# A change to a kernel

A Trainium2 kernel in raw Bass. Each change is traced through the code before it is run; then its result is given, and at the end why.

## The inputs

From the reference program:

~~~python
D_MODEL = 2048
BATCH = 1
SEQ = 512
DEPTH = 1
CHUNK = 64
Q_BLOCK = 128
N_MIXERS = 3
N_HEADS = 4
HEAD_DIM = 256
ATTN_WIDTH = N_HEADS * HEAD_DIM
DIFF_QK_DIM = HEAD_DIM // 2
D_FF = -(-8 * D_MODEL // (3 * 256)) * 256
RMS_EPS = 1e-6
DIFF_EPS = 1e-5
ALIBI_MAX_EXP = 8.0
HI = lax.Precision.HIGHEST
kernel_name = "chunk_causal_hybrid_fox_stickbreak_diffattn"
_drawn_inputs = setup_inputs
def setup_inputs(seed: int = 0) -> dict:
    key = jax.random.key(seed)
    keys = jax.random.split(key, 20)
    D, H, A = D_MODEL, N_HEADS, ATTN_WIDTH
    n_fox = len(range(0, DEPTH, N_MIXERS))
    n_sb = len(range(1, DEPTH, N_MIXERS))
    n_diff = len(range(2, DEPTH, N_MIXERS))
    def nrm(i, shape, scale):
        return jax.random.normal(keys[i], shape, jnp.float32) * scale
    return {
        "x": nrm(0, (BATCH, SEQ, D), 1.0),
        "norm_mix": 1.0 + nrm(1, (DEPTH, D), 0.02),
        "fox_w_in": nrm(2, (n_fox, D, 3 * A + H), D ** -0.5),
        "fox_b_f": 2.0 + nrm(3, (n_fox, H), 0.5),
        "fox_w_out": nrm(4, (n_fox, A, D), A ** -0.5),
        "sb_w_in": nrm(5, (n_sb, D, 3 * A), D ** -0.5),
        "sb_w_out": nrm(6, (n_sb, A, D), A ** -0.5),
        "diff_w_in": nrm(7, (n_diff, D, 3 * A), D ** -0.5),
        "diff_lambda_q1": nrm(8, (n_diff, DIFF_QK_DIM), 0.1),
        "diff_lambda_k1": nrm(9, (n_diff, DIFF_QK_DIM), 0.1),
        "diff_lambda_q2": nrm(10, (n_diff, DIFF_QK_DIM), 0.1),
        "diff_lambda_k2": nrm(11, (n_diff, DIFF_QK_DIM), 0.1),
        "diff_subln": 1.0 + nrm(12, (n_diff, HEAD_DIM), 0.02),
        "diff_w_out": nrm(13, (n_diff, A, D), A ** -0.5),
        "norm_ffn": 1.0 + nrm(14, (DEPTH, D), 0.02),
        "ffn_w_gate_up": nrm(15, (DEPTH, D, 2 * D_FF), D ** -0.5),
        "ffn_w_down": nrm(16, (DEPTH, D_FF, D), D_FF ** -0.5),
        "final_norm": 1.0 + nrm(17, (D,), 0.02),
    }
def setup_inputs(seed=0):
    import zlib
    import numpy as np
    out = dict(_drawn_inputs(seed))
    spreads = {}
    factors = {'norm_mix': 4.331, 'norm_ffn': 4.0, 'final_norm': 2.822}
    for name, (base, spread) in spreads.items():
        noise = np.random.default_rng([zlib.crc32(name.encode()), seed]).standard_normal(out[name].shape)
        drawn = base * np.exp(spread * noise) if base else spread * noise
        out[name] = __import__('jax').numpy.asarray(drawn.astype(out[name].dtype))
    for name, factor in factors.items():
        out[name] = (out[name] * factor).astype(out[name].dtype)
    return out
~~~

## The kernel

This version passes the check below. Parts that the changes do not touch are left out, as marked.

~~~python
from contextlib import ExitStack
import concourse.bass as bass
from concourse import mybir
F32 = mybir.dt.float32
F32R = mybir.dt.float32r
ALU = mybir.AluOpType
ACT = mybir.ActivationFunctionType
AX = mybir.AxisListType.X
P = 128
SLAB = 2048
RAW = 3
RING = 2
BANK = 512
RMS_EPS = 1e-6
FLT_MAX = 3.4028234e38
QK, VV = 4, 2
PER_HEAD = QK + VV
PASSES = ((0, 0), (0, 1), (1, 0))
class At:
    def __init__(self, off, per=0, i=0):
        assert per % (RAW * RING) == 0
        self.off, self.per, self.i = off, per, i
        self.raw, self.ring = off % RAW, off % RING
    def count(self, more=0):
        return self.per * self.i + (self.off + more)
    def landed(self):
        return (16 * (self.per // RAW)) * self.i + 16 * (self.off // RAW + 1)
    def plus(self, j):
        return At(self.off + j, self.per, self.i)
HALF = 256
# ... lines 31 to 44 left out
        self.first = 8 + 7 * self.nth if r is None else 7 * u
# ... lines 46 to 78 left out
    def count(self, e):
        return counted(SEVENS, SEVENS, self.r, 7 * self.j + self.step(e))
# ... lines 81 to 100 left out
def fox_layer(nc, x, norm_mix, w_in, b_f, w_out, norm_ffn, w_gu, w_down, norm_out, out):
    _, S, D = x.shape
    H = b_f.shape[1]
    A = w_out.shape[1]
    HD = A // H
    F = w_down.shape[1]
    NT, ND = S // P, D // P
# ... lines 108 to 114 stand in the diff
    SCALE = HD ** -0.5
    FIRST_WO = PER_HEAD * H
    FIRST_FFN = FIRST_WO + 2 * NC
# ... lines 118 to 127 left out
    w_in_v = w_in.rearrange("a (c p) n -> p (a c) n", p=P)
# ... lines 129 to 134 left out
    with ExitStack() as ctx:
        def sb(name, shape, dt=F32):
            return ctx.enter_context(nc.sbuf_tensor(name, shape, dt))
        def sem(name):
            return ctx.enter_context(nc.semaphore(name))
        def f32(ap):
            return ap.bitcast(F32)
# ... lines 142 to 155 left out
        hT_both = sb("hT", [P, 2, ND, S], F32R)
        split_both = sb("split", [P, 2, RING, SLAB], F32R)
        hT = [hT_both[:, part, :, :] for part in range(2)]
        split = [split_both[:, part, :, :] for part in range(2)]
        raw = sb("raw", [P, RAW, SLAB])
# ... lines 161 to 178 left out
        xres = xres_flat[:].rearrange("p (t d) -> p t d", d=D)
# ... lines 180 to 182 left out
        vT = sb("vT", [P, NH, S])
        decay_h = sb("decay_h", [P, S], F32R)
        tmp = sb("tmp", [P, 4, BANK])
# ... lines 186 to 188 left out
        wf = sb("wf", [P, ND, H])
        rows = sb("rows", [P, H, 4])
        row_of = sb("row_of", [P, 8])
        head_of = sb("head_of", [P, H])
        bf_all = sb("bf_all", [P, H])
        bf = sb("bf", [P, 1])
# ... lines 195 to 203 stand in the diff
        var = sb("var", [P, NT])
        rstd = sb("rstd", [P, NT])
        warm = f32(decay_s[:])
        ps = ctx.enter_context(nc.psum_tensor("ps", [P, 8, BANK], F32))
        PROJ = (0, 1)
        PVB = (2, 3)
        GATE = PVB[0]
# ... lines 211 to 219 stand in the diff
                                        for t in (hT_both, oT_both, split_both))
        s3_flat = s3_both[:, :].rearrange("p (n a) -> p n a", n=2)
        A11, A12, A21, A22 = (halves(hT_flat, at * SLAB) for at in range(4))
        S1, S2 = halves(oT_flat, 0), halves(oT_flat, SLAB)
        S3, S4 = halves(s3_flat, 0), halves(split_flat, SLAB)
        SEVEN = ((A11, 0), (S1, 1), (S2, 0), (A12, 3), (S3, 0), (S4, 2), (A22, 0))
# ... lines 226 to 271 left out
        DOWN_SEVEN = ((0, 0, 0, 1), (1, 1, 1, 1), (0, 0, 1, -1), (1, 0, 1, 1), (0, 1, 1, -1), (2, 0, 0, 1), (0, 1, 0, 1))
        def y_pair(dn, e):
            _, half, second, _ = DOWN_SEVEN[e]
# ... lines 275 to 278 left out
        LAST_UNIT = Unit(GROUPS - 2, G - 1)
        x_in = [sem(f"x_in{i}") for i in range(NT)]
        gain_in = sem("gain_in")
        wf_in = sem("wf_in")
        bf_in = sem("bf_in")
        raw_in = [sem(f"raw_in{i}") for i in range(RAW)]
        part_in = [sem(f"part_in{i}") for i in range(6)]
        out_done = sem("out_done")
        hi_ready = sem("hi_ready")
        lo_ready = sem("lo_ready")
        slab_used = sem("slab_used")
        const_set = sem("const_set")
        sq_done = sem("sq_done")
        stat = sem("stat")
# ... lines 293 to 300 stand in the diff
        h_turned = sem("h_turned")
        hT_hi = sem("hT_hi")
        hT_done = sem("hT_done")
        pad_hi = sem("pad_hi")
        pad_lo = sem("pad_lo")
        warmed = sem("warmed")
        f_done = sem("f_done")
        gate_v = sem("gate_v")
# ... lines 309 to 312 left out
        v_taken = sem("v_taken")
# ... lines 314 to 363 left out
        d_seeded = sem("d_seeded")
        block = ctx.enter_context(nc.Block())
        def tmp_row(tb):
# ... lines 367 to 395 stand in the diff
                eng.wait_ge(slab_used, at.per * at.i + (n + 1))
            elif n < FIRST_FFN:
                cb, second = divmod(n - FIRST_WO, 2)
                if second:
                    eng.wait_ge(y_done, NT * (cb + 1))
                else:
                    eng.wait_ge(slab_used, FIRST_WO + cb + 1)
            else:
                eng.wait_ge(slab_used, FIRST_WO + NC + (n - FIRST_FFN) + 1)
        def slab(halves, at, part, tile, cols):
            return halves[part][:, at.ring, tile * cols:(tile + 1) * cols]
        @block.sync
        def _(sp):
            def load(at, view, source, first=False):
                if not first:
                    sp.wait_ge(lo_ready, at.count(1 - RAW))
# ... lines 412 to 434 stand in the diff
                a = At(FIRST_WO + j)
                cb, kt = j // 2, (j % 2) * (NK // 2)
                load(a, tile_of(a, BANK), w_out_v[:, kt:kt + NK // 2, cb * BANK:(cb + 1) * BANK])
            for j in range(2):
                load(At(FIRST_FFN + j), tile_of(At(FIRST_FFN + j), P), w_gu_v[:, :, j * F:j * F + P])
            def load_part(r, name, i):
                n, _ = place(r, name, i)
                if name == "plain":
                    up, second, u = i % 4 >= 2, i % 2, 1 + i // 4
                else:
                    up, second, u = name in ("B12", "B22"), name in ("B21", "B22"), i
# ... lines 446 to 557 left out
            for tb in range(NT):
                for q, ready, count in ((2, out_act, 1), (0, out_act, 2), (1, out_dve, 1), (3, out_dve, 2)):
                    sp.wait_ge(ready, 2 * tb + count)
                    sp.dma_start(out_v[:, tb, q * BANK:(q + 1) * BANK], y(tb, q)).then_inc(out_done, 16)
            sp.wait_ge(out_done, 16 * NT * NC)
# ... lines 563 to 573 stand in the diff
            nc.gpsimd.affine_select(out=bound[:], in_=bound[:], compare_op=ALU.is_ge, fill=-FLT_MAX, base=0,
                                    pattern=[[-1, P]], channel_multiplier=1).then_inc(const_set, 1)
            nc.gpsimd.affine_select(out=rows[:], in_=rows[:], compare_op=ALU.not_equal, fill=1.0, base=0,
                                    pattern=[[-32, H], [-1, 4]], channel_multiplier=1).then_inc(const_set, 1)
# ... lines 578 to 583 left out
            for norm in range(2):
                for tb in range(NT):
# ... lines 586 to 589 left out
                    else:
                        pool.wait_ge(sq_done, NT + NT * NC * norm - NT + tb + 1)
                        step(nc.gpsimd.tensor_tensor(out=pairs[:], in0=sumsq[:, tb, 0:2], in1=sumsq[:, tb, 2:4],
                                                     op=ALU.add))
                        step(nc.gpsimd.tensor_tensor(out=v1, in0=pairs[:, 0:1], in1=pairs[:, 1:2], op=ALU.add))
                        total = v1
# ... lines 596 to 608 stand in the diff
                x1, x2 = (slot(place(at.r, name, at.u)[0]) for name in (into, other))
                nc.gpsimd.tensor_tensor(out=turn_of[:], in0=half[:], in1=half[:], op=ALU.add).then_inc(part_turns, 1)
                pool.dma_start(x1, x2, accum_op=ALU.add).then_inc(done, 16)
# ... lines 612 to 682 left out
                sum_of_two(tb)
            for first in (0, 2):
                mean_of_three(first)
# ... lines 686 to 692 stand in the diff
                act.wait_ge(raw_in[at.raw], at.landed())
# ... lines 694 to 712 stand in the diff
                    nc.scalar.activation(tmp_row(tb), ps[:, SC[tb], 0:(tb + 1) * P], ACT.Exp,
                                         bias=negmax[:, tb:tb + 1],
                                         accum_out=rowsum[:, tb:tb + 1]).then_inc(exp_done, 1)
# ... lines 716 to 721 left out
            def take_pT(h):
                for b in range(PT_BANKS):
                    act.wait_ge(pt_done, PT_BANKS * h + (b + 1))
                    nc.scalar.activation(pT[0][:, b * BANK:b * BANK + pt_cols[b]], ps[:, SC[b], 0:pt_cols[b]],
                                         ACT.Copy).then_inc(pt_hi, 1)
            def take_o(h):
                for d in range(NH):
# ... lines 729 to 735 stand in the diff
                fresh = before is None
                if not fresh:
                    split_hi(at.plus(1))
                    softmax(before)
# ... lines 740 to 749 left out
                take_qk(h, at, 2)
                split_hi(at.plus(4))
                if not fresh:
# ... lines 753 to 765 stand in the diff
                act.wait_ge(gate_s, 2)
                nc.scalar.activation(tmp[:, 3, :], tmp[:, 2, :], ACT.Ln, bias=1.0).then_inc(gate_s, 1)
            def square_x(tb):
                act.wait_ge(x_in[tb], 16)
                if tb >= 2:
                    act.wait_ge(sq_done, tb - 1)
# ... lines 772 to 796 stand in the diff
            with act.Fori(1, H) as h:
                head(At(0, PER_HEAD, h), h, before=h - 1)
            wo = At(FIRST_WO)
# ... lines 800 to 815 left out
            for cb in range(NC - 1):
# ... lines 817 to 820 left out
                if cb < NC - 2:
                    split_hi(wo.plus(2 * cb + 4))
            last = NC - 1
            def square_last(tb):
# ... lines 825 to 838 stand in the diff
            def scale_out(tb, cb):
                act.wait_ge(rstd_ready, NT * 2 + tb + 1)
                act.wait_ge(weighted, (0 if cb else NT) + tb + 1)
                nc.scalar.activation(y(tb, cb), y(tb, cb), ACT.Copy,
                                     scale=rstd[:, tb:tb + 1]).then_inc(out_act, 1)
# ... lines 844 to 1055 left out
        @block.vector
        def _(dve):
            def split_lo(at):
# ... lines 1059 to 1079 stand in the diff
            def softmax(h):
                for tb in range(NT):
                    dve.wait_ge(s_done, NT * h + (tb + 1))
# ... lines 1083 to 1099 left out
            def take_pT(h):
                for b in range(PT_BANKS):
                    at = slice(b * BANK, b * BANK + pt_cols[b])
                    dve.wait_ge(pt_hi, PT_BANKS * h + (b + 1))
                    nc.vector.tensor_tensor(pT[1][:, at], ps[:, SC[b], 0:pt_cols[b]], f32(pT[0][:, at]),
                                            ALU.subtract).then_inc(pt_ready, 1)
            def take_o(h):
                for d in range(NH):
# ... lines 1108 to 1114 stand in the diff
                                               ALU.mult, ALU.subtract).then_inc(qk_done, 1)
            def head(at, h, head_col, before=None):
                fresh = before is None
# ... lines 1118 to 1124 stand in the diff
                nc.vector.tensor_scalar(decay_h[:], f32(decay_s[:]), head_col, None,
# ... lines 1126 to 1155 stand in the diff
            dve.wait_ge(stat, 2)
            nc.vector.tensor_scalar(row_of[:, 6:8], row_of[:, 2:4], -1.0, None, ALU.mult).then_inc(stat, 1)
            nc.vector.tensor_tensor(row_of[:, 4:5], row_of[:, 0:1], row_of[:, 1:2], ALU.add).then_inc(stat, 1)
            nc.vector.tensor_tensor(row_of[:, 5:6], row_of[:, 2:3], row_of[:, 3:4], ALU.add).then_inc(stat, 1)
            z, soft, logs, cum, mixed = tmp[:, 0, :], tmp[:, 3, :], tmp[:, 1, :], tmp[:, 2, :], tmp[:, 3, :]
# ... lines 1161 to 1165 left out
            def gate_sums():
                def by_part(t):
                    return t.rearrange("p (n t) -> p n t", n=2)
                dve.wait_ge(f_done, 1)
                nc.vector.tensor_copy(by_part(logs), ps[:, GATE:GATE + 2, HALF:S]).then_inc(gate_v, 1)
                dve.wait_ge(gate_v, 1)
                nc.vector.tensor_tensor(by_part(cum), ps[:, GATE:GATE + 2, 0:HALF], by_part(logs),
                                        ALU.add).then_inc(gate_v, 1)
# ... lines 1174 to 1205 stand in the diff
            wo = At(FIRST_WO)
            split_lo(wo.plus(1))
            softmax(H - 1)
# ... lines 1209 to 1211 left out
            def add(count, cb, bank, tb):
# ... lines 1213 to 1216 left out
            for cb in range(NC - 1):
# ... lines 1218 to 1221 left out
                if cb < NC - 2:
                    split_lo(wo.plus(2 * cb + 4))
            cb = NC - 1
            dve.wait_ge(x_in[cb], 32)
# ... lines 1226 to 1244 stand in the diff
                for cb in (1, 3):
                    nc.vector.scalar_tensor_tensor(y(tb, cb), y(tb, cb), rstd[:, tb:tb + 1],
                                                   gain_out[:, cb * BANK:(cb + 1) * BANK],
                                                   ALU.mult, ALU.mult).then_inc(out_dve, 1)
# ... lines 1249 to 1455 left out
            def fourth_piece(i):
# ... lines 1457 to 1461 left out
                step(into, into, f32(S2[0][:, c]), ALU.add)
                dve.wait_ge(s_sum, 24 + 3 * i + 2)
                step(into, into, f32(S2[1][:, c]), ALU.add)
# ... lines 1465 to 1471 stand in the diff
            sum_piece(1)
            sum_piece(2)
            named_lo(None, 2, "plain", 2)
# ... lines 1475 to 1513 left out
        def _(pe):
            def products(bank, stationary, moving, tiles, first=True, last=True):
                for t in tiles:
                    for sp, mp in PASSES:
                        ins = nc.tensor.matmul(bank, stationary(sp, t), moving(mp, t),
# ... lines 1519 to 1540 stand in the diff
                pe.wait_ge(qk_done, QK * h + QK)
                for tb in range(NT):
                    t, keys = slice(tb * P, (tb + 1) * P), (tb + 1) * P
                    bank = ps[:, SC[tb], 0:keys]
# ... lines 1545 to 1548 left out
            def turn_v(h):
                pe.wait_ge(v_taken, VV * h + VV)
                for b in range(2):
                    for tb in (2 * b, 2 * b + 1):
                        for d in range(NH):
                            col = (tb % 2) * HD + d * P
                            ins = nc.tensor.transpose(ps[:, PVB[b], col:col + P], vT[:, d, tb * P:(tb + 1) * P],
# ... lines 1556 to 1577 left out
            def head(at, h, before=None):
# ... lines 1579 to 1590 left out
                for j in range(3, PER_HEAD):
                    pe.wait_ge(qk_done, QK * h + (j - 1))
                    project(at.plus(j), PROJ[j % 2]).then_inc(slab_used, 1)
            def stay_warm(n, bank=PROJ[0]):
# ... lines 1595 to 1628 stand in the diff
            wo = At(FIRST_WO)
            def mix(cb, tb, tiles, first=False, last=False):
                at = wo.plus(2 * cb)
                return products(ps[:, YB[cb % 2][tb], :], lambda part, k: oT[part][:, k, tb * P:(tb + 1) * P],
                                lambda part, k: slab(split, at.plus(k // 4), part, k % 4, BANK),
                                tiles, first=first, last=last)
# ... lines 1635 to 1649 left out
            for tb in range(NT):
                ins = mix(0, tb, late, last=True)
                ins.then_inc(y_done, 1)
            def half(cb, part, tb):
# ... lines 1654 to 1656 left out
                ins = mix(cb, tb, range(4 * part, 4 * part + 4), first=part == 0, last=part == 1)
                if part == 1:
                    ins.then_inc(y_done, 1)
                elif tb == NT - 1:
                    ins.then_inc(slab_used, 1)
            for cb in range(1, NC - 1):
                for part in range(2):
                    for tb in range(NT):
# ... lines 1665 to 1676 stand in the diff
                for k in tiles:
                    for part in range(2):
                        nc.tensor.matmul(out, slab(split, at, 0, k, P), h_ffn[part][:, h, k, :],
                                         start=k == 0 and part == 0, stop=False)
                pe.wait_ge(lo_ready, at.count(1))
                for k in tiles:
                    ins = nc.tensor.matmul(out, slab(split, at, 1, k, P), h_ffn[0][:, h, k, :],
                                           start=False, stop=k == ND - 1)
                return ins
            def plain_part(n, bank, second):
# ... lines 1687 to 1692 left out
                for k in range(QK8):
                    for part in range(2):
                        ins = nc.tensor.matmul(out, ring(None, 0, n)[:, k * P:(k + 1) * P], h_ffn[part][:, :, QK8 * second + k, :],
# ... lines 1696 to 1739 left out
            def down_product(dn, e):
# ... lines 1741 to 1750 left out
                def passes(part_of_t, parts_of_s, tiles, ends):
                    for i in range(dn.pairs):
                        for tile in tiles:
                            for part in parts_of_s:
                                ins = nc.tensor.matmul(
# ... lines 1756 to 1766 left out
                        passes(1, range(1), [tile], True).then_inc(d_product, 1)
                    return
                passes(0, range(2), range(2), False).then_inc(d_highs, 1)
# ... lines 1770 to 1781 stand in the diff
                plain_part(n, GU[(n // 4 + 1) % 2][n // 2 % 2], n % 2)
            unit(Unit(None, PLAIN))
# ... lines 1784 to 1820 left out
~~~

## The check

Each version is built for the chip and then run in the instruction-level simulator with its race detector on. The run must end, and the outputs must be finite and agree with the reference within bounds. A version can fail by a data race, a semaphore race, a deadlock, NaN or inf, wrong values, a read of memory that it has not written, or a refusal by the build. The simulator fills memory that was never written with NaN and refuses most reads of bytes that still belong to an earlier tile.

## Change 1, to the kernel above

~~~diff
--- before.py
+++ after.py
@@ -108,7 +108,6 @@
     NH = HD // P
     NK = A // P
     NC = D // BANK
-    OWN = (3, 4)
     G = 4
     GROUPS = F // P // G
     FFN = 3 * G
@@ -195,9 +194,10 @@
         negmax = sb("negmax", [P, NT])
         rowsum = sb("rowsum", [P, NT])
         rinv = sb("rinv", [P, NT])
-        sb("mixer_rest", [P, 248])
+        root_row = sb("root_row", [P, S])
         ident = sb("ident", [P, P])
         half = sb("half", [P, 1])
+        gain_col = sb("gain_col", [P, ND])
         turn_of = sb("turn_of", [P, 1])
         sumsq = sb("sumsq", [P, NT, NC])
         pairs = sb("pairs", [P, 2])
@@ -211,9 +211,12 @@
         SC = (4, 5, 6, 7)
         YB = ((0, 1, 7, 4), (2, 3, 5, 6))
         GU = ((2, 3), (0, 1))
+        TURN_BANKS = ((2, 0, 3, 1, 4, 5, 6, 7), (1, 4, 5, 6, 7, 1, 4, 5))
+        FIVE = 5
         def flat(t):
             return t[:, :, :].rearrange("p a b -> p (a b)")
         h_ffn = [flat(t).rearrange("p (h k t) -> p h k t", k=ND, t=HALF) for t in hT]
+        h_both = hT_both[:, :, :, :].rearrange("p n a b -> p n (a b)").rearrange("p n (h k t) -> p n h k t", k=ND, t=HALF)
         def halves(both, at):
             return [both[:, part, at:at + SLAB] for part in range(2)] + [both[:, :, at:at + SLAB]]
         hT_flat, oT_flat, split_flat = (t[:, :, :, :].rearrange("p n a b -> p n (a b)")
@@ -293,8 +296,17 @@
         var_step = sem("var_step")
         rstd_ready = sem("rstd_ready")
         h_ready = sem("h_ready")
-        scaled = sem("scaled")
-        h_pool = sem("h_pool")
+        gain_turned = sem("gain_turned")
+        gain_taken = sem("gain_taken")
+        x_turned = sem("x_turned")
+        x_hi = sem("x_hi")
+        x_lo = sem("x_lo")
+        first_hi = sem("first_hi")
+        first_lo = sem("first_lo")
+        root_spread = sem("root_spread")
+        root_turned = sem("root_turned")
+        root_set = sem("root_set")
+        rescaled = sem("rescaled")
         weighted = sem("weighted")
         out_act = sem("out_act")
         out_dve = sem("out_dve")
@@ -367,29 +379,20 @@
             return tmp[:, :, :].rearrange("p a b -> p (a b)")[:, p_at[tb]:p_at[tb] + (tb + 1) * P]
         pad = oT[0][:, 0:4, :].rearrange("p a b -> p (a b)").rearrange("p (k n) -> p k n", n=P)
         LOW = 16
-        def own_chunks(norm, tb, q):
-            return NT * sum(OWN[:norm]) + OWN[norm] * tb + q + 1
-        def shared_chunks(norm, tb, q):
-            return NT * (norm * NC - sum(OWN[:norm])) + (NC - OWN[norm]) * tb + q - OWN[norm] + 1
-        def wait_normalised(eng, norm, tb, q):
-            if q < OWN[norm]:
-                eng.wait_ge(h_ready, own_chunks(norm, tb, q))
-            else:
-                eng.wait_ge(h_pool, shared_chunks(norm, tb, q))
         COMPLETE = [(0, 2), (1, 2), (0, 0), (1, 0), (0, 3), (0, 1), (1, 3), (1, 1)]
         def squared(q, tile):
             return NT + NT * NC + 2 * q + tile + 1
         def y(tb, cb):
             return xres[:, tb, cb * BANK:(cb + 1) * BANK]
-        def turned(norm, tb, q):
-            if norm == 0 and tb == 1:
-                return (PROJ + PVB)[q], 0
-            before = tb - 1 if norm or tb != 2 else 0
-            return (YB[0] if norm else SC)[q], NT * NC * norm + NC * before + q + 1 if tb else 0
-        def turned_to(part, norm, tb, q):
-            if norm:
-                return h_ffn[part][:, tb // 2, 4 * q:4 * q + 4, (tb % 2) * P:(tb % 2 + 1) * P]
-            return hT[part][:, 4 * q:4 * q + 4, tb * P:(tb + 1) * P]
+        def turned(tb, q):
+            return YB[0][q], NC * (tb - 1) + q + 1 if tb else 0
+        def turned_to(part, tb, q):
+            return h_ffn[part][:, tb // 2, 4 * q:4 * q + 4, (tb % 2) * P:(tb % 2 + 1) * P]
+        def chunk_of(h, c):
+            return ps[:, TURN_BANKS[h][c // 2], (c % 2) * HALF:(c % 2 + 1) * HALF]
+        gain_rows = tmp[:, 0, 0:P]
+        def piece(t, j):
+            return t[:, 0, j * BANK:(j + 1) * BANK]
         def wait_used(eng, at):
             n = at.off
             if n < FIRST_WO:
@@ -412,23 +415,24 @@
                 sp.dma_start(view, source).then_inc(raw_in[at.raw], 16)
             def tile_of(at, cols):
                 return raw[:, at.raw, :].rearrange("p (k n) -> p k n", n=cols)
-            def load_head(h):
+            def load_head(h, start=0):
                 at = At(0, PER_HEAD, h)
-                for j in range(PER_HEAD):
+                for j in range(start, PER_HEAD):
                     a = at.plus(j)
                     col = h * HD + ((j // NH) * A + (j % NH) * P)
                     load(a, tile_of(a, P), w_in_v[:, :, bass.ds(col, P)],
                          first=isinstance(h, int) and j < RAW)
-            for tb in range(NT):
+            def load_x(tb):
                 sp.dma_start(xres[:, tb, :], x_v[:, tb, :]).then_inc(x_in[tb], 16)
-                if tb == 0:
-                    sp.dma_start(gain[:], norm_mix.rearrange("a d -> (a d)").partition_broadcast(P)
-                                 ).then_inc(gain_in, 16)
-                if tb == 1:
-                    with nc.allow_non_contiguous_dma(reason="the gate's four columns"):
-                        sp.dma_start(wf[:], w_in_v[:, :, 3 * A:3 * A + H]).then_inc(wf_in, 16)
+            load_x(0)
+            load_x(1)
+            with nc.allow_non_contiguous_dma(reason="the gate's four columns"):
+                sp.dma_start(wf[:], w_in_v[:, :, 3 * A:3 * A + H]).then_inc(wf_in, 16)
+            load(At(0), tile_of(At(0), P), w_in_v[:, :, 0:P], first=True)
+            load_x(2)
+            load_x(3)
             sp.dma_start(bf_all[:], b_f.rearrange("a h -> (a h)").partition_broadcast(P)).then_inc(bf_in, 16)
-            load_head(0)
+            load_head(0, 1)
             with sp.Fori(1, H) as h:
                 load_head(h)
             for j in range(2 * NC):
@@ -563,11 +567,12 @@
         @block.gpsimd
         def _(pool):
             nc.gpsimd.memset(warm, 0.0).then_inc(const_set, 1)
+            nc.gpsimd.memset(gain_rows, 0.0).then_inc(const_set, 1)
             nc.gpsimd.memset(half[:], -0.5).then_inc(const_set, 1)
             nc.gpsimd.memset(ident[:], 0.0).then_inc(const_set, 1)
             nc.gpsimd.memset(bound[:], FLT_MAX).then_inc(const_set, 1)
             nc.gpsimd.memset(rows[:], 0.0).then_inc(const_set, 1)
-            pool.wait_ge(const_set, 5)
+            pool.wait_ge(const_set, 6)
             nc.gpsimd.affine_select(out=ident[:], in_=ident[:], compare_op=ALU.not_equal, fill=1.0, base=0,
                                     pattern=[[-1, P]], channel_multiplier=1).then_inc(const_set, 1)
             nc.gpsimd.memset(oT[0][:, 0:4, :].bitcast(F32), 0.0).then_inc(const_set, 1)
@@ -596,13 +601,6 @@
                     step(nc.gpsimd.tensor_scalar(v1, total, 1.0 / D, RMS_EPS, ALU.mult, ALU.add))
                     nc.gpsimd.tensor_tensor(out=rstd[:, tb:tb + 1], in0=v1, in1=half[:],
                                             op=ALU.pow).then_inc(rstd_ready, 1)
-                    if tb == 0:
-                        pool.wait_ge(gain_in, 16 * (norm + 1))
-                    for q in range(OWN[norm], NC):
-                        pool.wait_ge(scaled, shared_chunks(norm, tb, q))
-                        nc.gpsimd.tensor_tensor(out=tmp[:, q, :], in0=tmp[:, q, :],
-                                                in1=gain[:, q * BANK:(q + 1) * BANK],
-                                                op=ALU.mult).then_inc(h_pool, 1)
             def part_by_dma(at, j, into, other, done):
                 if at.r is not None or j:
                     pool.wait_ge(part_turns, counted(2, 8, at.r, 2 * at.nth + j))
@@ -686,7 +684,8 @@
                 mean_of_three(first + 1)
                 mean_of_four(first)
                 mean_of_four(first + 1)
-        CONSTS = 9
+        CONSTS = 10
+        IDENT = 7
         @block.scalar
         def _(act):
             def split_hi(at, first=False):
@@ -694,19 +693,17 @@
                 if not first:
                     wait_used(act, at.plus(-RING))
                 nc.scalar.activation(split[0][:, at.ring, :], raw[:, at.raw, :], ACT.Copy).then_inc(hi_ready, 1)
-            def take_hT(norm, tb, chunks=range(NC)):
-                for q in chunks:
-                    act.wait_ge(h_turned, 4 * NT * norm + 4 * tb + q + 1)
-                    nc.scalar.activation(turned_to(0, norm, tb, q),
-                                         ps[:, turned(norm, tb, q)[0], :].rearrange("p (c t) -> p c t", t=P),
+            def take_hT(tb):
+                for q in range(NC):
+                    act.wait_ge(h_turned, NC * tb + q + 1)
+                    nc.scalar.activation(turned_to(0, tb, q),
+                                         ps[:, turned(tb, q)[0], :].rearrange("p (c t) -> p c t", t=P),
                                          ACT.Copy).then_inc(hT_hi, 1)
-            def scale(norm, tb):
-                act.wait_ge(rstd_ready, NT * norm + tb + 1)
-                for q in range(OWN[norm], NC):
-                    if tb:
-                        act.wait_ge(h_turned, 4 * NT * norm + 4 * tb + q - 3)
-                    nc.scalar.activation(tmp[:, q, :], y(tb, q), ACT.Copy,
-                                         scale=rstd[:, tb:tb + 1]).then_inc(scaled, 1)
+            def take_x(h, chunks=range(ND)):
+                for c in chunks:
+                    act.wait_ge(x_turned, 8 * h + c // 2 + 1)
+                    nc.scalar.activation(h_ffn[0][:, h, c, :], chunk_of(h, c), ACT.Copy,
+                                         scale=gain_col[:, c:c + 1]).then_inc(x_hi, 1)
             def softmax(h):
                 for tb in range(NT):
                     act.wait_ge(max_ready, NT * h + (tb + 1))
@@ -729,7 +726,7 @@
                     act.wait_ge(pv_done, NH * h + (d + 1))
                     nc.scalar.activation(oT[0][:, h * NH + d, :], ps[:, PVB[d], :], ACT.Copy).then_inc(o_hi, 1)
             def take_qk(h, at, j):
-                wait_used(act, at.plus(j))
+                act.wait_ge(rescaled, QK * h + (j + 1))
                 nc.scalar.activation(qk[j // NH][0][:, j % NH, :], ps[:, PROJ[j % 2], :], ACT.Copy,
                                      scale=SCALE if j < NH else 1.0).then_inc(qk_hi, 1)
             def head(at, h, before=None):
@@ -753,13 +750,9 @@
                     take_o(before)
                 take_qk(h, at, 3)
                 split_hi(at.plus(5))
-                for j in range(VV):
-                    wait_used(act, at.plus(QK + j))
-                    nc.scalar.activation(vT[:, j, :], ps[:, PROJ[j % 2], :], ACT.Copy).then_inc(v_taken, 1)
-                    if j == 0:
-                        split_hi(at.plus(6))
+                split_hi(at.plus(6))
             def gate_softplus():
-                act.wait_ge(gate_v, 4)
+                act.wait_ge(gate_v, 5)
                 nc.scalar.activation(tmp[:, 1, :], tmp[:, 0, :], ACT.Abs).then_inc(gate_s, 1)
                 act.wait_ge(gate_s, 1)
                 nc.scalar.activation(tmp[:, 2, :], tmp[:, 1, :], ACT.Exp, scale=-1.0).then_inc(gate_s, 1)
@@ -772,25 +765,27 @@
                 nc.scalar.activation(oT[1][:, NC * (tb % 2):NC * (tb % 2) + NC, :],
                                      xres[:, tb, :].rearrange("p (c n) -> p c n", n=BANK),
                                      ACT.Square, accum_out=sumsq[:, tb, 0:1]).then_inc(sq_done, 1)
+            act.wait_ge(const_set, 2)
+            act.dma_start(gain_rows[0:ND, :], norm_mix.rearrange("a (c p) -> (a c) p", p=P)).then_inc(gain_in, 16)
+            act.wait_ge(gain_turned, 1)
+            nc.scalar.activation(gain_col[:], ps[:, SC[3], 0:ND], ACT.Copy).then_inc(gain_taken, 1)
             square_x(0)
-            scale(0, 0)
-            take_hT(0, 0, range(0, NC // 2))
-            square_x(1)
-            take_hT(0, 0, range(NC // 2, NC))
+            act.wait_ge(gain_taken, 1)
+            take_x(0, range(0, 4))
             act.wait_ge(wf_in, 16)
             act.wait_ge(const_set, CONSTS)
             for r in range(4):
                 nc.scalar.activation(pad[:, :, r::32], wf[:], ACT.Copy).then_inc(pad_hi, 1)
-            scale(0, 1)
-            take_hT(0, 1)
+            take_x(0, range(4, ND))
+            act.wait_ge(raw_in[0], 16)
+            for j in range(4):
+                nc.scalar.activation(piece(split[0], j), piece(raw, j),
+                                     ACT.Copy).then_inc(first_hi if j < 3 else hi_ready, 1)
+            take_x(1)
+            split_hi(At(1), first=True)
+            square_x(1)
             square_x(2)
             square_x(3)
-            scale(0, 2)
-            split_hi(At(0), first=True)
-            take_hT(0, 2)
-            scale(0, 3)
-            take_hT(0, 3)
-            split_hi(At(1), first=True)
             act.wait_ge(gate_v, 2)
             act.dma_start(tmp[0:P - LOW, 3, :], tmp[LOW:P, 2, :]).then_inc(gate_moved, 16)
             head(At(0, PER_HEAD, 0), 0)
@@ -825,14 +820,14 @@
                 square(NT * last + tb + 1, last, tb, ps[:, YB[last % 2][tb], :])
             square_last(0)
             square_last(1)
-            take_hT(1, 0)
+            take_hT(0)
             square_last(2)
-            take_hT(1, 1)
+            take_hT(1)
             split_hi(wo.plus(2 * NC))
             split_hi(wo.plus(2 * NC + 1))
             square_last(3)
-            take_hT(1, 2)
-            take_hT(1, 3)
+            take_hT(2)
+            take_hT(3)
             def finish(tb):
                 scale_out(tb, 2)
                 scale_out(tb, 0)
@@ -1059,21 +1054,26 @@
                 dve.wait_ge(hi_ready, at.count(1))
                 nc.vector.tensor_tensor(split[1][:, at.ring, :], raw[:, at.raw, :],
                                         f32(split[0][:, at.ring, :]), ALU.subtract).then_inc(lo_ready, 1)
-            def take_hT(norm, tb):
-                for q in range(4):
-                    n = 4 * NT * norm + 4 * tb + q
-                    dve.wait_ge(hT_hi, n + 1)
-                    nc.vector.tensor_tensor(turned_to(1, norm, tb, q),
-                                            ps[:, turned(norm, tb, q)[0], :].rearrange("p (c t) -> p c t", t=P),
-                                            f32(turned_to(0, norm, tb, q)),
+            def take_hT(tb):
+                for q in range(NC):
+                    dve.wait_ge(hT_hi, NC * tb + q + 1)
+                    nc.vector.tensor_tensor(turned_to(1, tb, q),
+                                            ps[:, turned(tb, q)[0], :].rearrange("p (c t) -> p c t", t=P),
+                                            f32(turned_to(0, tb, q)),
                                             ALU.subtract).then_inc(hT_done, 1)
-            def normalise(norm, tb):
-                dve.wait_ge(rstd_ready, NT * norm + tb + 1)
+            def take_x(h, chunks=range(ND)):
+                for c in chunks:
+                    dve.wait_ge(x_hi, ND * h + c + 1)
+                    nc.vector.scalar_tensor_tensor(h_ffn[1][:, h, c, :], chunk_of(h, c), gain_col[:, c:c + 1],
+                                                   f32(h_ffn[0][:, h, c, :]), ALU.mult,
+                                                   ALU.subtract).then_inc(x_lo, 1)
+            def normalise(tb):
+                dve.wait_ge(rstd_ready, NT + tb + 1)
                 if tb == 0:
-                    dve.wait_ge(gain_in, 16 * (norm + 1))
-                for q in range(OWN[norm]):
+                    dve.wait_ge(gain_in, 16 * 2)
+                for q in range(NC):
                     if tb:
-                        dve.wait_ge(h_turned, 4 * NT * norm + 4 * tb + q - 3)
+                        dve.wait_ge(h_turned, NC * tb + q - 3)
                     nc.vector.scalar_tensor_tensor(tmp[:, q, :], y(tb, q),
                                                    rstd[:, tb:tb + 1], gain[:, q * BANK:(q + 1) * BANK],
                                                    ALU.mult, ALU.mult).then_inc(h_ready, 1)
@@ -1108,7 +1108,13 @@
                     dve.wait_ge(o_hi, NH * h + (d + 1))
                     nc.vector.tensor_tensor(oT[1][:, h * NH + d, :], ps[:, PVB[d], :],
                                             f32(oT[0][:, h * NH + d, :]), ALU.subtract).then_inc(o_ready, 1)
-            def take_qk(h, j):
+            def rescale(h, at, j, out, done):
+                wait_used(dve, at.plus(j))
+                nc.vector.tensor_tensor(out, ps[:, PROJ[j % 2], :], root_row[:], ALU.mult).then_inc(done, 1)
+            def take_v_rows(h, at, j):
+                rescale(h, at, QK + j, vT[:, j, :], v_taken)
+            def take_qk(h, at, j):
+                rescale(h, at, j, ps[:, PROJ[j % 2], :], rescaled)
                 dve.wait_ge(qk_hi, QK * h + (j + 1))
                 hi, lo = (part[:, j % NH, :] for part in qk[j // NH])
                 nc.vector.scalar_tensor_tensor(lo, ps[:, PROJ[j % 2], :], SCALE if j < NH else 1.0, f32(hi),
@@ -1118,7 +1124,7 @@
                 if not fresh:
                     split_lo(at.plus(1))
                     softmax(before)
-                take_qk(h, 0)
+                take_qk(h, at, 0)
                 split_lo(at.plus(2))
                 if fresh:
                     gate_decay()
@@ -1126,30 +1132,31 @@
                                         ALU.mult).then_inc(decay_ready, 1)
                 if not fresh:
                     take_v(before)
-                take_qk(h, 1)
+                take_qk(h, at, 1)
                 split_lo(at.plus(3))
                 if not fresh:
                     take_pT(before)
-                take_qk(h, 2)
+                take_qk(h, at, 2)
                 split_lo(at.plus(4))
                 if not fresh:
                     take_o(before)
-                take_qk(h, 3)
+                take_qk(h, at, 3)
                 split_lo(at.plus(5))
+                take_v_rows(h, at, 0)
                 split_lo(at.plus(6))
-            normalise(0, 0)
-            take_hT(0, 0)
-            normalise(0, 1)
+                take_v_rows(h, at, 1)
+            dve.wait_ge(gain_taken, 1)
+            take_x(0, range(0, 4))
             for r in range(4):
                 dve.wait_ge(pad_hi, r + 1)
                 nc.vector.tensor_tensor(pad[:, :, LOW + r::32], wf[:], f32(pad[:, :, r::32]),
                                         ALU.subtract).then_inc(pad_lo, 1)
-            take_hT(0, 1)
-            normalise(0, 2)
-            split_lo(At(0))
-            take_hT(0, 2)
-            normalise(0, 3)
-            take_hT(0, 3)
+            take_x(0, range(4, ND))
+            for j in range(4):
+                dve.wait_ge(first_hi if j < 3 else hi_ready, j + 1 if j < 3 else 1)
+                nc.vector.tensor_tensor(piece(split[1], j), piece(raw, j), f32(piece(split[0], j)),
+                                        ALU.subtract).then_inc(first_lo if j < 3 else lo_ready, 1)
+            take_x(1)
             split_lo(At(1))
             nc.vector.reduce_sum(head_of[:], rows[:], AX).then_inc(stat, 1)
             nc.vector.reduce_sum(row_of[:, 0:4], rows[:].rearrange("p h r -> p r h"), AX).then_inc(stat, 1)
@@ -1174,32 +1181,41 @@
             def gate_decay():
                 dve.wait_ge(gate_moved, 16)
                 dve.wait_ge(gate_v, 2)
-                nc.vector.tensor_scalar(z, cum, bf[:, 0:1], None, ALU.add).then_inc(gate_v, 1)
+                nc.vector.tensor_tensor(cum[0:P - LOW, :], cum[0:P - LOW, :], mixed[0:P - LOW, :],
+                                        ALU.add).then_inc(gate_v, 1)
                 dve.wait_ge(gate_v, 3)
-                nc.vector.tensor_tensor(z[0:P - LOW, :], z[0:P - LOW, :], mixed[0:P - LOW, :],
-                                        ALU.add).then_inc(gate_v, 1)
+                nc.vector.tensor_tensor(z, cum, root_row[:], ALU.mult).then_inc(gate_v, 1)
+                dve.wait_ge(gate_v, 4)
+                nc.vector.tensor_scalar(z, z, bf[:, 0:1], None, ALU.add).then_inc(gate_v, 1)
                 dve.wait_ge(gate_s, 3)
                 nc.vector.scalar_tensor_tensor(logs, z, 0.0, soft, ALU.min, ALU.subtract).then_inc(gate_v, 1)
-                dve.wait_ge(gate_v, 5)
+                dve.wait_ge(gate_v, 6)
                 nc.vector.memset(z, 1.0).then_inc(gate_v, 1)
-                dve.wait_ge(gate_v, 6)
+                dve.wait_ge(gate_v, 7)
                 nc.vector.tensor_tensor_scan(cum, z, logs, 0.0, ALU.mult, ALU.add).then_inc(gate_v, 1)
-                dve.wait_ge(gate_v, 7)
+                dve.wait_ge(gate_v, 8)
                 nc.vector.tensor_copy(decay_h[:], cum).then_inc(gate_v, 1)
-                dve.wait_ge(gate_v, 8)
+                dve.wait_ge(gate_v, 9)
                 nc.vector.tensor_tensor(logs, cum, f32(decay_h[:]), ALU.subtract).then_inc(gate_v, 1)
                 dve.wait_ge(stat, 5)
                 nc.vector.tensor_scalar(mixed, f32(decay_h[:]), row_of[:, 0:1], row_of[:, 5:6], ALU.mult,
                                         ALU.add).then_inc(gate_v, 1)
                 nc.vector.tensor_scalar(z, f32(decay_h[:]), row_of[:, 6:7], row_of[:, 4:5], ALU.mult,
                                         ALU.add).then_inc(gate_v, 1)
-                dve.wait_ge(gate_v, 11)
+                dve.wait_ge(gate_v, 12)
                 nc.vector.scalar_tensor_tensor(decay_t[:], logs, row_of[:, 1:2], mixed, ALU.mult,
                                                ALU.add).then_inc(gate_v, 1)
                 nc.vector.scalar_tensor_tensor(decay_s[:], logs, row_of[:, 7:8], z, ALU.mult,
                                                ALU.add).then_inc(gate_v, 1)
-                dve.wait_ge(gate_v, 13)
+                dve.wait_ge(gate_v, 14)
             gate_sums()
+            for tb in range(NT):
+                dve.wait_ge(rstd_ready, tb + 1)
+                nc.vector.tensor_scalar(vT[:, 0, tb * P:(tb + 1) * P], warm[:, 0:P], rstd[:, tb:tb + 1], None,
+                                        ALU.add).then_inc(root_spread, 1)
+            dve.wait_ge(root_turned, 1)
+            nc.vector.tensor_copy(root_row[:], ps[:, SC[0], :]).then_inc(root_set, 1)
+            dve.wait_ge(root_set, 1)
             head(At(0, PER_HEAD, 0), 0, head_of[:, 0:1])
             with dve.Fori(1, H) as h:
                 head(At(0, PER_HEAD, h), h, head_of[:, bass.ds(h, 1)], before=h - 1)
@@ -1226,19 +1242,19 @@
             def add_last(tb):
                 add(NT * cb + tb + 1, cb, YB[cb % 2][tb], tb)
             add_last(0)
-            normalise(1, 0)
+            normalise(0)
             add_last(1)
-            take_hT(1, 0)
-            normalise(1, 1)
+            take_hT(0)
+            normalise(1)
             add_last(2)
-            take_hT(1, 1)
-            normalise(1, 2)
+            take_hT(1)
+            normalise(2)
             add_last(3)
             split_lo(wo.plus(2 * NC))
-            normalise(1, 3)
+            normalise(3)
             split_lo(wo.plus(2 * NC + 1))
-            take_hT(1, 2)
-            take_hT(1, 3)
+            take_hT(2)
+            take_hT(3)
             def finish(tb):
                 dve.wait_ge(rstd_ready, NT * 2 + tb + 1)
                 dve.wait_ge(gain_in, 16 * 3)
@@ -1465,7 +1481,7 @@
             def fourth_low(i):
                 c = slice(i * S, (i + 1) * S)
                 low(S4[1][:, c], qq[:], f32(S4[0][:, c]), 12 + i + 1)
-            dve.wait_ge(hT_done, 4 * NT * 2)
+            dve.wait_ge(hT_done, NC * NT)
             sum_piece(0)
             named_lo(None, 0, "plain", 0)
             named_lo(None, 1, "plain", 1)
@@ -1519,22 +1535,37 @@
                                                start=first and t == tiles[0] and (sp, mp) == PASSES[0],
                                                stop=last and t == tiles[-1] and (sp, mp) == PASSES[-1])
                 return ins
-            def turn(norm, tb):
+            def turn(tb):
                 for q in range(4):
-                    bank, used = turned(norm, tb, q)
-                    wait_normalised(pe, norm, tb, q)
+                    bank, used = turned(tb, q)
+                    pe.wait_ge(h_ready, NC * tb + q + 1)
                     if used:
                         pe.wait_ge(hT_done, used)
                     for c in range(4):
                         ins = nc.tensor.transpose(ps[:, bank, c * P:(c + 1) * P],
                                                   tmp[:, q, c * P:(c + 1) * P], ident[:])
                     ins.then_inc(h_turned, 1)
-            ALL = slice(0, S)
-            EARLY, LATE = slice(0, S // 2), slice(S // 2, S)
-            def project(at, bank, tokens=ALL, tiles=range(ND)):
-                pe.wait_ge(lo_ready, at.count(1))
-                return products(ps[:, bank, tokens], lambda part, k: slab(split, at, part, k, P),
-                                lambda part, k: hT[part][:, k, tokens], tiles, first=tiles[0] == 0,
+            def turn_x(tb, chunks=range(ND)):
+                h, second = divmod(tb, 2)
+                pe.wait_ge(x_in[tb], 16)
+                for c in chunks:
+                    if h and not second and c % 2 == 0:
+                        if c >= 2 * FIVE:
+                            pe.wait_ge(x_lo, ND + c - 2 * FIVE + 2)
+                        else:
+                            pe.wait_ge(x_lo, 2 * TURN_BANKS[0].index(TURN_BANKS[1][c // 2]) + 2)
+                    ins = nc.tensor.transpose(chunk_of(h, c)[:, second * P:(second + 1) * P],
+                                              xres[:, tb, c * P:(c + 1) * P], ident[:])
+                    if second and c % 2 == 1:
+                        ins.then_inc(x_turned, 1)
+            BOTH = slice(0, 2)
+            EARLY, LATE = 0, 1
+            def project(at, bank, h=BOTH, tiles=range(ND), wait=True):
+                if wait:
+                    pe.wait_ge(lo_ready, at.count(1))
+                out = ps[:, bank, :].rearrange("p (h t) -> p h t", t=HALF)
+                return products(out[:, h, :], lambda part, k: slab(split, at, part, k, P),
+                                lambda part, k: h_ffn[part][:, h, k, :], tiles, first=tiles[0] == 0,
                                 last=tiles[-1] == ND - 1)
             def scores(h):
                 pe.wait_ge(decay_ready, h + 1)
@@ -1595,34 +1626,45 @@
                 for _ in range(n):
                     ins = nc.tensor.matmul(ps[:, bank, :], warm[:, 0:P], warm, start=True, stop=True)
                 ins.then_inc(warmed, 1)
-            def gate(tokens, tiles):
-                out = ps[:, GATE + (tokens == LATE), :].rearrange("p (n t) -> p n t", n=2)
-                for k in tiles:
-                    ins = nc.tensor.matmul(out, pad[:, k, :], hT_both[:, :, k, tokens], start=k == 0, stop=k == ND - 1)
+            def gate(h):
+                out = ps[:, GATE + h, :].rearrange("p (n t) -> p n t", n=2)
+                pe.wait_ge(x_lo, ND * h + 2)
+                for k in range(ND):
+                    pe.wait_ge(x_lo, ND * h + k + 1)
+                    ins = nc.tensor.matmul(out, pad[:, k, :], h_both[:, :, h, k, :], start=k == 0, stop=k == ND - 1)
                 return ins
             first = At(0)
             pe.wait_ge(const_set, 1)
-            stay_warm(4)
+            stay_warm(4, SC[3])
+            pe.wait_ge(const_set, IDENT)
+            pe.wait_ge(gain_in, 16)
+            nc.tensor.transpose(ps[:, SC[3], 0:P], gain_rows, ident[:]).then_inc(gain_turned, 1)
+            turn_x(0, range(0, ND - 2))
+            pe.wait_ge(gain_taken, 1)
+            turn_x(0, range(ND - 2, ND))
+            turn_x(1)
             pe.wait_ge(const_set, CONSTS)
-            turn(0, 0)
-            stay_warm(4)
-            pe.wait_ge(warmed, 2)
-            turn(0, 1)
-            pe.wait_ge(hT_done, 4)
-            stay_warm(2, SC[0])
-            pe.wait_ge(hT_done, 4 * (NT // 2))
             pe.wait_ge(pad_lo, 4)
-            gate(EARLY, range(0, 3 * ND // 4))
-            pe.wait_ge(warmed, 3)
-            turn(0, 2)
-            gate(EARLY, range(3 * ND // 4, ND))
-            project(first, PROJ[0], EARLY, range(0, ND // 2))
-            turn(0, 3)
-            project(first, PROJ[0], EARLY, range(ND // 2, ND))
-            pe.wait_ge(hT_done, 4 * NT)
-            gate(LATE, range(ND)).then_inc(f_done, 1)
+            gate(EARLY)
+            turn_x(2, range(0, 2 * FIVE))
+            for j in range(2):
+                pe.wait_ge(first_lo, j + 1)
+                project(first, PROJ[0], EARLY, range(4 * j, 4 * j + 4), wait=False)
+            turn_x(3, range(0, 2 * FIVE))
+            pe.wait_ge(first_lo, 3)
+            project(first, PROJ[0], EARLY, range(8, 12), wait=False)
+            project(first, PROJ[0], EARLY, range(12, ND))
+            for c in range(2 * FIVE, ND, 2):
+                turn_x(2, range(c, c + 2))
+                turn_x(3, range(c, c + 2))
+            gate(LATE).then_inc(f_done, 1)
             project(first, PROJ[0], LATE).then_inc(slab_used, 1)
-            project(first.plus(1), PROJ[1]).then_inc(slab_used, 1)
+            project(first.plus(1), PROJ[1], tiles=range(0, ND // 2))
+            pe.wait_ge(root_spread, NT)
+            for tb in range(NT):
+                ins = nc.tensor.transpose(ps[:, SC[0], tb * P:(tb + 1) * P], vT[:, 0, tb * P:(tb + 1) * P], ident[:])
+            ins.then_inc(root_turned, 1)
+            project(first.plus(1), PROJ[1], tiles=range(ND // 2, ND)).then_inc(slab_used, 1)
             head(At(0, PER_HEAD, 0), 0)
             with pe.Fori(1, H) as h:
                 head(At(0, PER_HEAD, h), h, before=h - 1)
@@ -1665,12 +1707,12 @@
                         half(cb, part, tb)
             for tb, part in ((0, 0), (1, 0), (0, 1), (1, 1), (2, 0)):
                 half(NC - 1, part, tb)
-            turn(1, 0)
+            turn(0)
             half(NC - 1, 1, 2)
             half(NC - 1, 0, 3)
-            turn(1, 1)
+            turn(1)
             half(NC - 1, 1, 3)
-            turn(1, 2)
+            turn(2)
             def early(at, bank, h, tiles=range(ND)):
                 out = ps[:, bank, h * HALF:(h + 1) * HALF]
                 pe.wait_ge(hi_ready, at.count(1))
@@ -1770,12 +1812,12 @@
                 pe.wait_ge(d_lo, dn.count(e) + 1)
                 passes(1, range(1), range(2), True).then_inc(d_product, 1)
             at = At(FIRST_FFN)
-            pe.wait_ge(hT_done, 4 * NT + 4 * (NT // 2))
+            pe.wait_ge(hT_done, NC * (NT // 2))
             early(at, GU[0][0], 0)
             early(at.plus(1), GU[0][1], 0, range(0, ND // 2))
-            turn(1, 3)
+            turn(3)
             early(at.plus(1), GU[0][1], 0, range(ND // 2, ND))
-            pe.wait_ge(hT_done, 4 * NT * 2)
+            pe.wait_ge(hT_done, NC * NT)
             early(at, GU[0][0], 1).then_inc(slab_used, 1)
             early(at.plus(1), GU[0][1], 1).then_inc(slab_used, 1)
             for n in range(8):
~~~

### Trace

1. The diff, in order.
- `OWN` goes. `mixer_rest` (992 bytes) becomes `root_row` (2048), and `gain_col` (64) is added.
- `TURN_BANKS`, `FIVE` and `h_both` are added. `scaled` and `h_pool` go; eleven semaphores arrive.
- Helpers `turned`, `turned_to`, `chunk_of`, `gain_rows` and `piece` change.
- SP reorders the x and slab loads; the first gain load moves to the ACT queue, into `tmp` row 0.
- Pool gains a memset and loses the gain products. `CONSTS` is 10, `IDENT` 7.
- ACT: `take_x`, pieces of slab 0, `take_qk` on `rescaled`, no V copy.
- DVE: `take_x`, `rescale`, `take_v_rows`, renumbered `gate_v`, `root_row`.
- PE: `turn_x`, `project` by halves, new prologue, `hT_done` renumbered.

2. Space: growth is 1056 + 64 bytes. The left-out buffers prevent forming a total. `root_row` is longer than the filler it replaces, and its mixer reads precede the FFN's overlays.

3. Constants. Pool increments `const_set` for warm (1), `gain_rows` (2), half, ident, bound and rows (6), then ident's select (7). ACT's DMA waits 2, so the rows are zeroed before 16 of them are filled. PE waits `IDENT` = 7 and `gain_in` 16. The three remaining initialisers give 10 = `CONSTS`.

4. Gain column. PE transposes `gain_rows` into bank 7; ACT copies columns 0:16 to `gain_col`, so `gain_col[p,c]` is gain[128c+p]. Chunks 14 and 15 of `turn_x(0)` also use bank 7, and `pe.wait_ge(gain_taken, 1)` stands before them. ACT and DVE both wait `gain_taken` before using it as a scalar.

5. `turn_x` for h=0. Pairs use banks 2,0,3,1,4,5,6,7. `x_turned` rises only at tb=1, odd c, by which time both chunks and both halves of that bank are written. ACT's chunk 0 waits 1, chunk 15 waits 8. DVE's chunk c waits `x_hi` c+1.

6. Can h=1 overwrite an unread bank? Pairs use banks 1,4,5,6,7,1,4,5. c=0: index of bank 1 is 3, waits `x_lo` 8, covering chunks 6 and 7. c=8: bank 7, waits 16. c=10: second use of bank 1, waits 16+10-10+2 = 18, covering h=1 chunks 0 and 1. c=14: waits 22, bank 5's chunks 4 and 5. Those counts need `turn_x(3, range(0,10))`, already issued. Neither overwrite nor cycle.

7. ACT reads chunk c+1 while DVE may read chunk c of the same bank for even c. The Trainium skill's PSUM page says two engines reading one bank × quadrant collide on silicon. The check is a simulator run; the accesses are two reads of disjoint columns and nothing is overwritten. Whether its detector counts read with read is not shown. This remains a risk.

8. Accumulating banks. `gate(EARLY)` writes bank 2 after `x_lo` 2 and ends after 16. Project EARLY then writes bank 0, columns 0:256; the intervening transposes touch banks 1,4,5,6,7. LATE's start clears bank 0's bits, but EARLY has finished and data stay, as the PSUM page states. `gate(LATE)` in bank 3 reaches `x_lo` 32 before project 1 writes bank 1, used last by chunks 10 and 11.

9. Slab 0 in pieces. ACT signals `first_hi` 1..3, then `hi_ready` 1; DVE signals `first_lo` 1..3, then `lo_ready` 1. PE tiles 4j..4j+3 are columns 512j onward and wait j+1; tiles 12..15 wait `lo_ready` 1. Slab 3's raw load waits `lo_ready` 1, set by the last in-order DVE piece.

10. `root_row`. DVE adds `rstd` to zero `warm` in `vT[:,0]`, four times; PE waits `root_spread` 4 and transposes to bank 4, giving each row rstd by token. Bank 4 was last read by take_x chunks 12 and 13, covered by `x_lo` 32. Deadlock? DVE needs `f_done` (already issued by PE) and `rstd_ready` 4, from ACT squares after `take_x(1)` and `split_hi(At(1))`; none needs PE's second half-project. `decay_s` is overwritten only later on DVE. `root_set` orders the first use.

11. Normalisation moves past the projection: (W·gain·x)·rstd is the same sum. `rescale` has one PSUM and one SBUF input and writes fp32, legal on VectorE. ACT waits `rescaled` 4h+j+1, and DVE's subtraction follows `qk_hi`, closing its own read-after-write. PE reuses the bank after `qk_done`, as printed for j=3..5.

12. V. DVE writes `vT` after slab_used 5 and 6; `turn_v` waits `v_taken` 2h+2. The preceding head's turn is finished because DVE's `take_v(before)` comes earlier in the same head. For head 0, `root_turned` protects `vT`. ACT's `split_hi(6)` waits slab_used 5, from project 4, which needs only `lo_ready` 5 and `qk_done` 3. No cycle in h=0, 1 or 3. The PE wait before the next head's bank 0 is left out.

13. Gate. `gate_sums` gives 1,2. Then cum add 3, z product 4, bias 5 = ACT's wait; logs 6, ones 7, scan 8, copy 9, logs 10, two affine 11,12, two outputs 13,14. Each wait matches. The add writes `cum` only after `gate_moved` 16 ends the DMA's read of it. ACT's overwriting of rows 1, 2 and 3 follows DVE's reads through count 5.

14. xres is now read by PE. ACT's later qk writes follow `rescaled`, hence slab_used, hence all `turn_x`; ACT's own squares are ordered before them too, through `sq_done`, `rstd_ready` and DVE's `rescaled`. Any overlay there stays ordered.

15. Second norm. Counts lose those of norm 0 (12 on `h_ready`, 16 on the others): `h_ready` 4tb+q+1, `h_turned` 4tb+q+1, `hT_done` 8 then 16. `gain_in` 32 is one ACT load plus the next gain load. That next load's own wait is left out.

16. Forecast: no printed count fails. The riskiest access is the reuse of the transposing banks by h=1, closed by the `x_lo` waits. What remains are ACT/DVE paired reads of a bank and unseen waits. A pass is likelier than not.

Verdict before the run: it passes the check (chance of passing: 70 in 100).

### Result

The version failed with a data race.

~~~text
PsumBankConflict: PSUM bank conflict (core 0): DVE READ(ps) and the earlier Activation READ(ps) both use PSUM bank 2, partitions 0-31, and nothing orders them: the earlier instruction is Activation instruction #5 and engine DVE is only synchronized with Activation instructions through #4.
Prior Instruction I-1011 : ACT Activation wait:S[x_turned]>=1 out=[dt.float32r@hT_set+256:[[16384, 128], [1, 256]]] in=[dt.float32@ps_set+1280:[[4096, 128], [1, 256]], 0, dt.float32@gain_col_set+1:[[16, 128], [1, 1]], 0] func=ActivationFunctionType.Copy  update:S[x_hi]++1
Current Instruction I-2500 : DVE TensorScalarPtr wait:S[x_hi]>=1 out=[dt.float32r@hT_set+8192:[[16384, 128], [1, 256]]] in=[dt.float32@ps_set+1024:[[4096, 128], [1, 256]], dt.float32@gain_col_set:[[16, 128], [1, 1]], dt.float32@hT_set:[[16384, 128], [1, 256]]] op0=AluOpType.mult reverse0=False op1=AluOpType.subtract reverse1=False apply_transpose=False is_tensor_scalar_addr=False is_scalar_tensor_tensor=True is_tensor_tensor_scan=False negate_second_output=False  update:S[x_lo]++1
~~~

## Trying a fix

Step 7 of the trace already found this: ACT's instruction I-1011 reads chunk 1 (ps offset 1280) on `x_turned` 1, while DVE's I-2500 reads chunk 0 (offset 1024) on `x_hi` 1. Both use bank 2; synchronization reaches Activation #4, not #5. DVE must await the pair's second increment.

~~~diff
--- before.py
+++ after.py
@@ -1064,5 +1064,5 @@
             def take_x(h, chunks=range(ND)):
                 for c in chunks:
-                    dve.wait_ge(x_hi, ND * h + c + 1)
+                    dve.wait_ge(x_hi, ND * h + 2 * (c // 2) + 2)
                     nc.vector.scalar_tensor_tensor(h_ffn[1][:, h, c, :], chunk_of(h, c), gain_col[:, c:c + 1],
                                                    f32(h_ffn[0][:, h, c, :]), ALU.mult,
~~~

For chunk c the wait becomes 16h + 2(c // 2) + 2, so ACT has finished both chunks of the bank before DVE reads either. Every range in `take_x` starts and ends on a pair, and both ACT reads share one `x_turned` count, so no cycle arises. PE's reuse still follows `x_lo`. No count or space changes. Hidden faults in the gain load, the rescaled projections or left-out waits remain possible. Chance of passing: 77 in 100.

The patched version passed the check.

The run confirms that waiting for both of ACT's reads clears the report at every pair of both halves; the patched version was not run on a chip. It cures the fault: the wait adds only the order that a shared bank requires. Given up is DVE's start on an even chunk while ACT reads the odd one beside it; the rest of the change stays. No other printed line needs the same repair.

## Why change 1 failed

The deciding rule is in the message and in the Trainium skill's PSUM page: ScalarE and VectorE reads of one bank × quadrant collide, at disjoint columns too. Before the change, `take_hT` read a whole bank per chunk, so `hT_hi` followed ACT's only read there. A chip would be harmed if the reads overlap: error status 1004 and mostly wrong read data (not run).

The trace in hindsight. Step 7 found the exact pair and cited the rule, then discounted it: "the accesses are two reads of disjoint columns and nothing is overwritten." The page says that reads against reads and disjoint columns collide too, so neither point was a defence. It left open whether the detector counts a read against a read, although the rule it had cited gave no ground to expect such reads to be excused. The printed waits, `8 * h + c // 2 + 1` for ACT and `ND * h + c + 1` for DVE, decided the case before the run.

Step 5 recited those counts and checked only that data were ready, not that the bank was quiet. Step 16's "no printed count fails" is false, since the DVE count fails, and its "riskiest access" names the bank reuse closed in step 6 instead of this pair. Step 7 called it "a risk"; it is a violation at each even chunk, and the patched version passed once that count alone was changed.

To carry over. When a PSUM bank is split into chunks that ScalarE and VectorE read in turn, check that each engine's access is ordered, one way or the other, against every access by the other engine to that bank in the same quadrant, and not only against its access to the same chunk. Reads of disjoint columns conflict as well.
